# A change to a kernel

A Trainium2 kernel in raw Bass. Each change is traced through the code before it is run; then its result is given, and at the end why.

## The inputs

From the reference program:

~~~python
D_MODEL = 1024
BATCH = 1
SEQ = 512
DEPTH = 2
DEC_BATCH = 8
DEC_SEQ = 4
PAST_LEN = 2048
PAGE_SIZE = 128
HEAD_DIM = 64
N_HEADS_A = 6
D_A = N_HEADS_A * HEAD_DIM
D_B = 384
N_BLOCKS_B = 6
BLOCK_B = D_B // N_BLOCKS_B
N_HEADS_C = 4
DK_C = 64
DV_C = 64
D_C = N_HEADS_C * DV_C
D_MIX = D_A + D_B + D_C
DILATED_CONFIGS = ((128, 1), (512, 4), (2048, 16))
MAX_WINDOW = 2048
LOCAL_BLK = 128
CONV_W = 4
LRU_C = 8.0
MLSTM_CHUNK = 128
D_FF = 2816
D_PLE = 256
EPS = 1e-6
NEG = -1e30
SPLIT_SIZES = (D_A, D_A, D_A, D_B, D_B, D_C, D_C, D_C, D_C, N_HEADS_C, N_HEADS_C)
SPLIT_IDX = tuple(int(s) for s in np.cumsum(SPLIT_SIZES)[:-1])
N_IN = int(sum(SPLIT_SIZES))
kernel_name = "hybrid_dilated_rglru_mlstm_step"
~~~

The reference program's inputs, by name, type and shape:

~~~text
x_prompt: float32 [1, 512, 1024]
x_sample: float32 [8, 4, 1024]
cache_k: float32 [2, 8, 2048, 6, 64]
cache_v: float32 [2, 8, 2048, 6, 64]
state_conv: float32 [2, 8, 3, 384]
state_h: float32 [2, 8, 384]
state_C: float32 [2, 8, 4, 64, 64]
state_n: float32 [2, 8, 4, 64]
state_m: float32 [2, 8, 4]
p_prompt: float32 [2, 1, 512, 256]
p_sample: float32 [2, 8, 4, 256]
g_f1_pre: float32 [2, 1024]
w_f1_gate: float32 [2, 1024, 2816]
w_f1_up: float32 [2, 1024, 2816]
w_f1_down: float32 [2, 2816, 1024]
g_f1_post: float32 [2, 1024]
g_mix_pre: float32 [2, 1024]
w_in: float32 [2, 1024, 2952]
conv_w: float32 [2, 4, 384]
conv_b: float32 [2, 384]
w_rg_a: float32 [2, 6, 64, 64]
b_rg_a: float32 [2, 384]
w_rg_x: float32 [2, 6, 64, 64]
b_rg_x: float32 [2, 384]
lru_lambda: float32 [2, 384]
b_mlstm_i: float32 [2, 4]
b_mlstm_f: float32 [2, 4]
g_out_a: float32 [2, 384]
g_out_b: float32 [2, 384]
g_out_c: float32 [2, 256]
w_out: float32 [2, 1024, 1024]
g_mix_post: float32 [2, 1024]
g_f2_pre: float32 [2, 1024]
w_f2_gate: float32 [2, 1024, 2816]
w_f2_up: float32 [2, 1024, 2816]
w_f2_down: float32 [2, 2816, 1024]
g_f2_post: float32 [2, 1024]
g_ple_pre: float32 [2, 1024]
w_ple_gate: float32 [2, 1024, 1024]
w_ple_proj: float32 [2, 256, 1024]
g_ple_post: float32 [2, 1024]
~~~

## The kernel

This version passes the check below. Parts that the changes do not touch are left out, as marked.

~~~python
import numpy as np
from contextlib import ExitStack, contextmanager
import concourse.bass as bass
from concourse import mybir
F32 = mybir.dt.float32
F32R = mybir.dt.float32r
ALU = mybir.AluOpType
ACT = mybir.ActivationFunctionType
EXP_LN = "natural_log_exp_and_others"
P = 128
DEPTH, D, SEQ, NB, NT = 2, 1024, 512, 8, 4
TOK = SEQ + NB * NT
HALF = TOK // 2
DFF, HD, HA, HC, DB, DPLE = 2816, 64, 6, 4, 384, 256
KT = D // P
FT = DFF // P
W_BUF = 2048
KEYS = 512 + 384
KEYS_NEW = 16
KS = KEYS + KEYS_NEW
EPS = 1e-6
NEG = -1e30
# ... lines 23 to 28 stand in the diff
CH_D1 = CH_F1 + C_UP
CH_IN = CH_D1 + C_DOWN
CH_OUT = CH_IN + C_IN
CH_F2 = CH_OUT + C_OUT
CH_D2 = CH_F2 + C_UP
CH_PJ = CH_D2 + C_DOWN
CH_PG = CH_PJ + C_PJ
CHUNKS = CH_PG + C_PG
DOWN_BLOCKS = (8, 7, 7)
(G_F1PRE, G_F1POST, G_MIXPRE, G_MIXPOST, G_F2PRE, G_F2POST, G_PLEPRE, G_PLEPOST) = range(0, 64, 8)
CONV_W, CONV_B, B_RA, B_RX, LAM, G_A, G_B, G_C, B_I, B_F, NPAR = 64, 76, 79, 82, 85, 88, 91, 94, 96, 97, 98
D_HALF1, D_HALF2, D_SPNEG, D_SPPOS, ND = 0, 8, 16, 19, 22
K_ID, K_ONE, K_BLK = 0, 128, 256
K_PADD, K_PMUL = 384, 896
K_SADD = 1408
K_SMUL = K_SADD + KS
K_SELH = K_SMUL + KS
K_SEL2 = K_SELH + 512
K_RST = K_SEL2 + 256
NCONST = K_RST + TOK
S_CP, S_CS, S_HP, S_HS, NSB = 0, 9, 81, 84, 108
GELU_1 = 2.0 * (2.0 / np.pi) ** 0.5
# ... lines 51 to 58 left out
    def __init__(self, sem, per_layer, ahead=0, unit=1):
        self.sem, self.per, self.ahead, self.unit = sem, per_layer, ahead, unit
    def at(self, layer, n):
        return layer * (self.per * self.unit) + (n + self.ahead) * self.unit
# ... lines 63 to 67 left out
    def link(self, ins, hold=False):
        ins.then_inc(self.s.sem, 1)
        self.n += 1
        self.eng.wait_ge(self.s.sem, self.s.at(self.layer, self.n + self.f * self.per_turn))
        if hold:
            self.eng.nop(nofuse=True)
# ... lines 74 to 84 left out
def build(nc, I, O):
    x_in, weights, par, rgw, consts, pe_in = I["x"], I["weights"], I["par"], I["rgw"], I["consts"], I["pe"]
    ctx = ExitStack()
    with ctx:
        base = (nc.sbuf_base + 63) // 64 * 64
        here = [base]
        def place(name, shape, dt=F32, at=None):
            size = int(np.prod(shape[1:])) * 4
            offset = here[0] if at is None else at
            if at is None:
                here[0] += (size + 31) // 32 * 32
                assert here[0] <= nc.sbuf_usable_end, (name, here[0], nc.sbuf_usable_end)
            return nc.alloc_sbuf_tensor_at(name, shape, dt, offset=offset), offset, offset + (size + 31) // 32 * 32
        x, _, _ = place("x", [P, KT, 2, HALF])
        xh, a_xh, _ = place("xh", [P, KT, 2, HALF], F32R)
        xl, a_xl, e_xl = place("xl", [P, KT, 2, HALF], F32R)
        hh, a_h, _ = place("hh", [P, FT, 2, HALF], F32R)
        hl, _, e_h = place("hl", [P, FT, 2, HALF], F32R)
        raw, _, _ = place("raw", [P, 2, 8 * P])
        wh, _, _ = place("wh", [P, 2, 8 * P], F32R)
        wl, _, _ = place("wl", [P, 2, 8 * P], F32R)
        act_out, a_e, _ = place("act_out", [P, 2, 2, HALF])
        rstd, _, _ = place("rstd", [P, 2, HALF])
        acc, _, _ = place("acc", [P, 2, HALF])
        sq, a_sq, _ = place("sq", [P, 2, 2, HALF])
        tmp, a_tmp, _ = place("tmp", [P, 2, 2, HALF])
        con, _, _ = place("con", [P, NCONST])
        pc, _, _ = place("pc", [P, NPAR])
        dc, _, _ = place("dc", [P, ND])
        sp, _, _ = place("sp", [P, 5, 4])
        stat, _, _ = place("stat", [P, 3, 4])
        rg, _, _ = place("rg", [P, 2, 3, P])
        y_ff, _, _ = place("y_ff", [P, KT, 2, HALF], at=a_xl)
        z, _, a = place("z", [P, NZ, TOK], at=a_h)
        a_kv = a
        kv, _, e = place("kv", [P, 4, 7 * 384], at=a_kv)
        assert e <= e_h
        y_z, _, e = place("y_z", [P, KT, 2, HALF], at=a_h)
        pe_raw, _, e = place("pe_raw", [P, 2, 2, HALF], at=e)
        ph, _, e = place("ph", [P, 2, 2, HALF], F32R, at=e)
        pl, _, e = place("pl", [P, 2, 2, HALF], F32R, at=e)
        assert e <= e_h
        xc, _, e = place("xc", [P, 3, TOK], at=a_kv)
        gt, _, e = place("gt", [P, 3, 2, TOK], at=e)
        av, _, e = place("av", [P, 3, TOK], at=e)
        bv, _, e = place("bv", [P, 3, TOK], at=e)
        xs, _, e = place("xs", [P, 3, NB, 7], at=e)
        h0, _, e = place("h0", [P, 3, NB], at=e)
        sb_, _, e = place("sb", [P, NSB], at=e)
        ht, _, e = place("ht", [P, 3, NB], at=e)
        a_b2 = e
        rows, _, e = place("rows", [HC, 7, TOK], at=a_kv)
        LF, BR, GR, GG, MT, DW, FB = range(7)
        wi, _, e = place("wi", [P, 2, TOK], at=e)
        em, _, e = place("em", [P, 2, TOK], at=e)
        wt, _, e = place("wt", [P, HC, P], at=e)
        at_, _, e = place("at", [P, HC, P], at=e)
        gc, _, e = place("gc", [P, 5, HC], at=e)
        hc, _, e = place("hc", [P, 2, TOK], at=e)
        qw, _, e = place("qw", [P, 2, TOK], at=e)
        kw, _, e = place("kw", [P, HC, HD], at=e)
# ... lines 146 to 152 stand in the diff
        kc, _, e = place("kc", [P, 5, HC * HD], at=e)
        va, _, e = place("va", [P, 5, HC, HD + 1], at=e)
        cs, _, e = place("cs", [P, NB, 2, HD + 1], at=e)
# ... lines 156 to 161 stand in the diff
        assert e <= e_xl, (e, e_xl)
        pp, _, _ = place("pp", [P, 2, SEQ], at=a_e)
        ptp, _, _ = place("ptp", [P, 2, 4, P], at=a_sq)
        ps_, _, _ = place("psm", [P, KS], at=a_tmp)
        ge, _, e = place("ge", [P, 3, TOK], at=a_sq)
        gr, _, _ = place("gr", [P, 4, 2, HALF], at=a_kv)
        psum = ctx.enter_context(nc.psum_tensor("psum", [P, 8, 512], F32))
        def T(i):
            return psum[:, 2 * i:2 * i + 2, 0:HALF]
        ident, ones, blk = con[:, K_ID:K_ID + P], con[:, K_ONE:K_ONE + P], con[:, K_BLK:K_BLK + P]
        def signal(name, per_layer, ahead=0, unit=1):
            return Signal(ctx.enter_context(nc.semaphore(name)), per_layer, ahead, unit)
        loaded = [signal(f"chunk_loaded_{s}", CHUNKS // 2, 0, 16) for s in range(2)]
        hi = signal("chunk_hi_ready", CHUNKS)
        lo = signal("chunk_lo_ready", CHUNKS)
        part_used = signal("down_part_used", 4 * KT)
        const_loaded = signal("const_loaded", 0, 0, 16)
        x_loaded = signal("x_loaded", 0, 0, 16)
# ... lines 180 to 186 stand in the diff
        sc_stored = signal("memory_state_stored", 3, 0, 16)
        x_stored = signal("x_stored", 0, 0, 16)
        layer_done = signal("layer_done", 1)
        sq_ready = signal("square_ready", 64, 8)
        sq_added = signal("square_added", 28)
        sq_used = signal("x_square_used", 32)
        yn_ready = signal("normed_y_ready", 32)
        stat_done = signal("y_mean_square_done", 4)
        rstd_ready = signal("rstd_ready", 8)
        n_ready = signal("normed_ready", 5 * KT)
        nh_ready = signal("normed_hi_ready", 5 * KT)
        nl_ready = signal("normed_lo_ready", 5 * KT)
        xn_ready = signal("x_ready", 32)
        gate_done = signal("gate_done", 2 * FT)
        up_done = signal("up_done", 2 * FT)
        silu_ready = signal("silu_ready", 2 * FT)
        h_ready = signal("h_ready", 2 * FT, 2)
        hh_ready = signal("h_hi_ready", 2 * FT)
        hl_ready = signal("h_lo_ready", 2 * FT, 2)
        out_done = signal("out_tile_done", 3 * KT)
        y_ready = signal("y_ready", 3 * KT, 4)
        z_done = signal("z_tile_done", NZ)
        z_ready = signal("z_ready", NZ, 2)
# ... lines 210 to 230 left out
        b_done = signal("branch_done", 1)
        tm_done = signal("transposed", 11)
        tm_ready = signal("token_major_ready", 11)
        fb_ready = signal("forget_abs_ready", 1)
        fe_ready = signal("forget_log_ready", 1)
# ... lines 236 to 249 left out
        cu_done = signal("memory_update_done", 4 + NB)
        cu_ready = signal("memory_ready", 4 + NB)
        oc_ready = signal("output_gate_ready", 1)
# ... lines 253 to 271 left out
        kv_used = signal("kv_used", 16)
        gs_ready = signal("group_square_ready", 8)
        gst_done = signal("group_mean_done", 4)
        gr_ready = signal("group_rstd_ready", 4)
        block = ctx.enter_context(nc.Block())
        @block.sync
        def _(sy):
            sy.dma_start(con[:, :], consts).then_inc(const_loaded.sem, 16)
            for k in range(2):
                sy.dma_start(raw[:, k, :], weights[k]).then_inc(loaded[k].sem, 16)
            sy.dma_start(x[:], x_in).then_inc(x_loaded.sem, 16)
            with sy.Fori(0, DEPTH) as L:
                def chunks(first, count):
                    with sy.Fori(0, count // 2) as f:
                        for k in range(2):
                            sy.wait_ge(lo.sem, lo.at(L, first + k + 1) + f * 2)
                            sy.dma_start(raw[:, k, :], weights[L * CHUNKS + f * 2 + (first + k + 2)]) \
                              .then_inc(loaded[k].sem, 16)
                sy.wait_ge(layer_done.sem, L + 1)
                sy.dma_start(pc[:, :], par[L]).then_inc(par_loaded.sem, 16)
                sy.dma_start(rg[:], rgw[L]).then_inc(par_loaded.sem, 16)
                chunks(CH_F1, CH_IN + 2 - CH_F1)
# ... lines 294 to 320 stand in the diff
                sy.dma_start(pe_raw[:], pe_in[L]).then_inc(pe_loaded.sem, 16)
                chunks(CH_PJ, C_PJ + C_PG)
            sy.wait_ge(layer_done.sem, DEPTH + 1)
            sy.dma_start(O["x"], x[:]).then_inc(x_stored.sem, 16)
            sy.wait_ge(x_stored.sem, 16)
            sy.wait_ge(z_stored.sem, 16 * 2 * DEPTH)
            sy.wait_ge(sb_stored.sem, 16 * DEPTH)
            sy.wait_ge(sc_stored.sem, 16 * 3 * DEPTH)
            sy.wait_ge(loaded[0].sem, 16 * (CHUNKS // 2 * DEPTH + 1))
            sy.wait_ge(loaded[1].sem, 16 * (CHUNKS // 2 * DEPTH + 1))
        @block.tensor
        def _(pe):
            def mean_square(L, n):
                pe.wait_ge(sq_added.sem, sq_added.at(L, 7 * n + 7))
                for h in range(2):
                    ins = pe.matmul(T(0)[:, h, :], ones, acc[:, h, :], start=True, stop=True)
                ins.then_inc(stat_done.sem, 1)
            def x_mean_square(sq_base):
                for k in range(KT):
                    pe.wait_ge(sq_ready.sem, sq_base + (k + 1))
                    for h in range(2):
                        ins = pe.matmul(T(0)[:, h, :], ones, sq[:, k % 2, h, :], start=(k == 0), stop=(k == KT - 1))
# ... lines 343 to 394 left out
            def mix_tensor(pe, L):
# ... lines 396 to 420 left out
                for t in range(5):
                    n = P if t < 4 else 32
                    ins = pe.transpose(psum[0:n, 4, t * HC:(t + 1) * HC], rows[:, GR, t * P:t * P + n],
                                       ident[0:HC, 0:HC])
# ... lines 425 to 427 left out
                for w, row in enumerate((DW, MT)):
                    for c in range(2):
                        t = T(2 * w + c)
                        for h in range(2):
                            ins = pe.matmul(t[:, h, :], con[0:HC, K_SEL2 + c * P:K_SEL2 + (c + 1) * P],
                                            rows[:, row, h * HALF:(h + 1) * HALF], start=True, stop=True)
                        ins.then_inc(wb_done.sem, 1)
                pe.wait_ge(wb_ready.sem, wb_ready.at(L, 4))
                def spread_g(t):
# ... lines 437 to 439 left out
                    for h in range(HC):
                        ins = pe.matmul(psum[:, t % 2, h * P:h * P + n],
                                        con[0:HC, K_SELH + h * P:K_SELH + (h + 1) * P],
                                        rows[:, GG, t * P:t * P + n], start=True, stop=True)
                    ins.then_inc(gb_done.sem, 1)
                def qk(t):
                    n = P if t < 4 else 32
                    if t >= 2:
                        pe.wait_ge(at_ready.sem, at_ready.at(L, t - 1))
                        pe.nop(nofuse=True)
                    for h in (0, 2, 1, 3):
                        r = slice(HD * (h % 2), HD * (h % 2) + HD)
                        if h == 1:
                            steps.link(ins, hold=True)
                        ins = pe.matmul(psum[0:n, 2 + t % 2, h * P:h * P + n], z[r, ZKC + h // 2, t * P:t * P + n],
                                        z[r, ZQC + h // 2, t * P:t * P + n], start=True, stop=True)
                    ins.then_inc(sc_done.sem, 1)
                def read(t):
                    n = P if t < 4 else 32
                    if t >= 2:
                        pe.wait_ge(hc_ready.sem, hc_ready.at(L, t - 1))
                    pe.wait_ge(at_ready.sem, at_ready.at(L, t + 1))
                    if t == 1:
# ... lines 463 to 468 stand in the diff
                        for c in range(2):
                            h, r = 2 * c + p, slice(HD * p, HD * p + HD)
                            for den in range(2):
                                o = psum[r, 4 + t % 2, den * 256 + c * P:den * 256 + c * P + n]
                                w = va[0:n, t, h, 0:HD] if not den else con[0:n, K_ONE:K_ONE + HD]
                                ins = pe.matmul(o, w, at_[0:n, h, 0:n], start=True, stop=(t == 0))
                                if 1 <= t < 4:
                                    w = cp[r, c, 0:HD] if not den else cp[r, c, HD:HD + 1].to_broadcast([HD, HD])
                                    ins = pe.matmul(o, w, qw[r, c, t * P:t * P + n], start=False, stop=True)
                                if t == 4:
                                    for b in range(NB):
                                        w = (cs[r, b, c, 0:HD] if not den
                                             else cs[r, b, c, HD:HD + 1].to_broadcast([HD, HD]))
                                        k = den * 256 + c * P + NT * b
                                        ins = pe.matmul(psum[r, 4 + t % 2, k:k + NT], w,
                                                        qw[r, c, SEQ + NT * b:SEQ + NT * b + NT],
                                                        start=False, stop=(b == NB - 1))
                    ins.then_inc(nd_done.sem, 1)
                def update(t):
                    pe.wait_ge(kw_ready.sem, kw_ready.at(L, t + 1))
                    if t < 4:
                        if t >= 2:
                            pe.wait_ge(cu_ready.sem, cu_ready.at(L, t - 1))
                        for c in range(2):
                            ins = pe.matmul(psum[:, 6 + t % 2, c * 130:(c + 1) * 130], kw[:, 2 * c:2 * c + 2, :],
                                            va[:, t, 2 * c:2 * c + 2, :], start=True, stop=True)
                        ins.then_inc(cu_done.sem, 1)
                    else:
                        for b in range(NB):
                            pe.wait_ge(cu_ready.sem, cu_ready.at(L, 4 + b - 1))
                            for c in range(2):
                                ins = pe.matmul(psum[:, 6 + b % 2, c * 130:(c + 1) * 130],
                                                kwm[:, b, 2 * c:2 * c + 2, :], va[0:32, 4, 2 * c:2 * c + 2, :],
# ... lines 502 to 512 left out
                pe.wait_ge(cu_ready.sem, cu_ready.at(L, 4 + NB))
                def scores(u):
                    h, qb = u // 4, u % 4
                    r, n = slice(HD * (h % 2), HD * (h % 2) + HD), (qb + 1) * P
# ... lines 517 to 528 left out
                def values(u):
                    h, qb = u // 4, u % 4
                    r = slice(HD * (h % 2), HD * (h % 2) + HD)
# ... lines 532 to 534 left out
                    for kb in range(qb + 1):
                        ins = pe.matmul(psum[r, 6 + u % 2, 0:P], vt[:, kb, h * HD:(h + 1) * HD],
# ... lines 537 to 609 left out
            with pe.Fori(0, DEPTH) as L:
                steps = Steps(pe, pe_steps, L)
# ... lines 612 to 617 left out
                def z_tile(first, j, f=None):
                    more = 0 if f is None else f * 4
                    pe.wait_ge(z_ready.sem, z_ready.at(L, first + j - 1) + more)
                    pe.wait_ge(lo.sem, lo.at(L, CH_IN + first + j + 1) + more)
# ... lines 622 to 624 left out
                    ins.then_inc(z_done.sem, 1)
                with pe.Fori(0, Z_B // 4) as f:
                    for j in range(4):
                        z_tile(0, j, f)
                for j in range(4):
                    z_tile(Z_B, j)
                    if j < 3:
                        recurrent_gates(L, j)
                with pe.Fori(0, (NZ - Z_B) // 4 - 1) as f:
                    for j in range(4):
                        z_tile(Z_B + 4, j, f)
                pe.wait_ge(z_ready.sem, z_ready.at(L, NZ))
# ... lines 637 to 639 left out
                out_tiles(L, KT, CH_OUT, False)
# ... lines 641 to 672 left out
                steps.end()
        @block.scalar
        def _(act):
# ... lines 676 to 685 left out
            def inverse_rms(L, n):
# ... lines 687 to 690 left out
                steps.link(act.activation(rstd[:], T(0), ACT.Ln, bias=EPS, scale=1.0 / D))
                act.activation(rstd[:], rstd[:], ACT.Exp, scale=-0.5).then_inc(rstd_ready.sem, 1)
# ... lines 693 to 728 left out
            def recurrent_sigmoids(L, j):
                for i in range(2):
                    act.wait_ge(rg_done.sem, rg_done.at(L, 2 * j + i + 1))
                    b_ = pc[:, (B_RA, B_RX)[i] + j:(B_RA, B_RX)[i] + j + 1]
                    act.activation(gt[:, j, i, :].rearrange("p (h n) -> p h n", h=2), T(2 + i),
                                   ACT.Sigmoid, bias=b_).then_inc(rg_ready.sem, 1)
            def recurrent_scalar(L, step):
                if step == 0:
                    act.wait_ge(ge_in.sem, ge_in.at(L, 1))
                    act.activation(ge[:], ge[:], ACT.Sigmoid).then_inc(ge_out.sem, 1)
                elif step == 1:
                    act.wait_ge(dc_ready.sem, dc_ready.at(L, 1))
                    act.wait_ge(rg_ready.sem, rg_ready.at(L, 6))
                    for j in range(3):
                        ins = act.activation(bv[:, j, :], gt[:, j, 0, :], ACT.Tanh,
                                             scale=dc[:, D_SPPOS + j:D_SPPOS + j + 1])
                    ins.then_inc(ab_ready.sem, 1)
                elif step == 2:
                    for j in range(3):
                        ins = act.activation(av[:, j, :], gt[:, j, 0, :], ACT.Exp,
                                             scale=dc[:, D_SPNEG + j:D_SPNEG + j + 1])
                    ins.then_inc(ab_ready.sem, 1)
                elif step == 4:
                    act.wait_ge(bb_ready.sem, bb_ready.at(L, 1))
                    act.activation(bv[:], gt[:, :, 0, :], ACT.Sqrt).then_inc(bs_ready.sem, 1)
            def mix_scalar(L):
                act.wait_ge(z_done.sem, z_done.at(L, NZ))
                for u in range(11):
                    b = 4 + u % 4
                    act.wait_ge(tm_done.sem, tm_done.at(L, u + 1))
                    if u < 8 and u % 2 == 0:
                        act.copy(vt[:, u // 2, :], psum[:, b, 0:384]).then_inc(tm_ready.sem, 1)
                    elif u in (8, 9):
                        act.copy(vs[:, u - 8, :], psum[0:KEYS_NEW, b, 0:384]).then_inc(tm_ready.sem, 1)
                    else:
                        t, r = (u // 2, slice(0, P)) if u < 8 else (4, slice(0, 32))
# ... lines 765 to 775 stand in the diff
                        act.activation(dst[:, c, :].rearrange("p (h n) -> p h n", h=2), T(2 * w + c), ACT.Exp,
                                       scale=(1.0, -1.0)[w]).then_inc(wb_ready.sem, 1)
                act.wait_ge(gc_ready.sem, gc_ready.at(L, 1))
                for t in range(5):
                    n = P if t < 4 else 32
                    act.wait_ge(gb_done.sem, gb_done.at(L, t + 1))
                    if t:
                        act.wait_ge(kw_ready.sem, kw_ready.at(L, t))
                    for h in range(HC):
                        ins = act.activation(wt[0:n, h, 0:n], psum[0:n, t % 2, h * P:h * P + n], ACT.Exp,
                                             scale=-1.0, bias=gc[0:n, t, h:h + 1])
                    ins.then_inc(we_ready.sem, 1)
                for i in range(STEPS_A):
                    if i < 24:
                        act.wait_ge(mx_ready.sem, mx_ready.at(L, i + 1))
                        n = (i % 4 + 1) * P
                        act.activation(pp[:, i % 2, 0:n], pp[:, i % 2, 0:n], ACT.Exp, scale=SCALE,
                                       bias=stat[:, i % 2, 1:2]).then_inc(e_ready.sem, 1)
                    if 2 <= i < 26:
                        u = i - 2
                        n = (u % 4 + 1)
                        act.wait_ge(pt_done.sem, pt_done.at(L, u + 1))
# ... lines 798 to 801 left out
                    for g in range(2):
                        if i == S_MAX[g]:
                            act.wait_ge(smx_ready.sem, smx_ready.at(L, g + 1))
                            act.activation(ps_[:, :], ps_[:, :], ACT.Exp, scale=SCALE,
                                           bias=stat[:, 2, 1:2]).then_inc(se_ready.sem, 1)
# ... lines 807 to 819 left out
                act.wait_ge(sc_stored.sem, sc_stored.at(L, 3))
# ... lines 821 to 823 left out
                for n in range(4):
                    act.wait_ge(gst_done.sem, gst_done.at(L, n + 1))
                    steps.link(act.activation(gr[:, n], T(n), ACT.Ln, bias=EPS,
                                              scale=1.0 / (DB if n < 2 else HD)))
                    act.activation(gr[:, n], gr[:, n], ACT.Exp, scale=-0.5).then_inc(gr_ready.sem, 1)
# ... lines 829 to 835 left out
            act.preload_act_table_set(EXP_LN)
            with act.Fori(0, DEPTH) as L:
                steps = Steps(act, act_steps, L)
                act.wait_ge(lam_ready.sem, lam_ready.at(L, 1))
                act.activation(sp[:, 1, :], sp[:, 0, :], ACT.Exp, scale=-1.0).then_inc(lam_exp.sem, 1)
# ... lines 841 to 843 left out
                out_tiles(L, 0, CH_D1, 0, 0, y_ff)
                act.preload_act_table_set(EXP_LN)
                inverse_rms(L, 1)
                x_squares(L, 0)
                inverse_rms(L, 2)
                normed_hi(L, N_MIX)
                def z_tile(first, j, f=None):
                    act.wait_ge(z_done.sem, z_done.at(L, first + j + 1) + (0 if f is None else f * 4))
                    split(j % 2, loads(L, CH_IN + first + j, f, 4))
                    dst = z[:, first + j, :] if f is None else z[:, bass.ds(f * 4 + (first + j), 1), :]
                    dst = (dst.rearrange("p (h n) -> p h n", h=2) if f is None
                           else dst.rearrange("p k (h n) -> p (k h) n", h=2))
                    act.copy(dst, T(j % 2)).then_inc(z_ready.sem, 1)
                with act.Fori(0, Z_B // 4) as f:
                    for j in range(4):
                        z_tile(0, j, f)
                for j in range(4):
                    z_tile(Z_B, j)
                    if j < 3:
                        recurrent_sigmoids(L, j)
                    else:
                        recurrent_scalar(L, 0)
# ... lines 866 to 873 stand in the diff
                inverse_rms(L, 3)
                x_squares(L, 1)
                inverse_rms(L, 4)
                normed_hi(L, N_F2)
                gate_up(L, 1)
                out_tiles(L, 2 * KT, CH_D2, 1, 2, y_ff)
                act.wait_ge(pe_loaded.sem, pe_loaded.at(L, 1))
                act.copy(ph[:], pe_raw[:]).then_inc(p_ready.sem, 1)
                act.preload_act_table_set(EXP_LN)
                inverse_rms(L, 5)
                act.wait_ge(pj_done.sem, pj_done.at(L, 4))
                split(0, loads(L, CH_PJ))
                x_squares(L, 2)
                inverse_rms(L, 6)
                normed_hi(L, N_PLE)
                act.wait_ge(pj_done.sem, pj_done.at(L, KT))
                split(1, loads(L, CH_PJ + 1))
                act.preload_act_table(ACT.Sigmoid)
                for d in range(KT):
                    act.wait_ge(pg_done.sem, pg_done.at(L, d + 1))
                    split(d % 2, loads(L, CH_PG + d))
                    act.wait_ge(ye_ready.sem, ye_ready.at(L, d - 1))
                    act.activation(act_out[:, d % 2], T(d % 2), ACT.Sigmoid).then_inc(pg_ready.sem, 1)
                    act.wait_ge(ye_ready.sem, ye_ready.at(L, d + 1))
                    square(L, 3, d, y_z[:, d])
                act.preload_act_table_set(EXP_LN)
                inverse_rms(L, 7)
                x_squares(L, 3)
                steps.end()
        @block.vector
        def _(ve):
# ... lines 905 to 956 left out
            def prepare(L):
# ... lines 958 to 964 left out
                link = steps.link
# ... lines 966 to 978 left out
            def mix_vector(L):
                link = steps.link
                ve.wait_ge(z_ready.sem, z_ready.at(L, 3))
# ... lines 982 to 1000 left out
                ve.tensor_copy(sb_[:, S_CP:S_CS].rearrange("p (j t) -> p j t", j=3), z[:, 0:3, SEQ - 3:SEQ])
                ve.tensor_copy(sb_[:, S_CS:S_HP].rearrange("p (j b t) -> p j b t", j=3, b=NB), xs[:, :, :, 4:7])
                ve.wait_ge(z_ready.sem, z_ready.at(L, 6))
                gb = z[:, ZGB:ZGB + 3, :]
                link(ve.tensor_tensor(ge[:], gb, gb, ALU.mult))
                link(ve.tensor_scalar(ge[:], ge[:], float(GELU_3), float(GELU_1), ALU.mult, ALU.add))
                ve.tensor_tensor(ge[:], ge[:], gb, ALU.mult).then_inc(ge_in.sem, 1)
                ve.wait_ge(rg_ready.sem, rg_ready.at(L, 6))
                ve.tensor_tensor(xc[:], xc[:], gt[:, :, 1, :], ALU.mult)
                ve.wait_ge(ab_ready.sem, ab_ready.at(L, 2))
                link(ve.tensor_tensor(gt[:, :, 0, :], av[:], av[:], ALU.mult))
                ve.scalar_tensor_tensor(gt[:, :, 0, :], gt[:, :, 0, :], 1.0, bv[:], ALU.add, ALU.mult) \
                  .then_inc(bb_ready.sem, 1)
                ve.wait_ge(bs_ready.sem, bs_ready.at(L, 1))
                link(ve.tensor_tensor(bv[:], bv[:], xc[:], ALU.mult))
                for j in range(3):
                    ve.tensor_tensor_scan(gt[:, j, 1, 0:SEQ], av[:, j, 0:SEQ], bv[:, j, 0:SEQ], 0.0, ALU.mult, ALU.add)
                a_s, b_s, h_s = (v.rearrange("p j (b t) -> p j b t", t=NT)
                                 for v in (av[:, :, SEQ:TOK], bv[:, :, SEQ:TOK], gt[:, :, 1, SEQ:TOK]))
                for t in range(NT):
                    before = h0[:] if t == 0 else h_s[:, :, :, t - 1]
                    link(ve.tensor_tensor(ht[:], a_s[:, :, :, t], before, ALU.mult))
                    link(ve.tensor_tensor(h_s[:, :, :, t], ht[:], b_s[:, :, :, t], ALU.add))
                ve.tensor_copy(sb_[:, S_HP:S_HS].rearrange("p (j o) -> p j o", o=1), gt[:, :, 1, SEQ - 1:SEQ])
                ve.tensor_copy(sb_[:, S_HS:NSB].rearrange("p (j b) -> p j b", j=3), h_s[:, :, :, NT - 1])
                ve.wait_ge(ge_out.sem, ge_out.at(L, 1))
# ... lines 1027 to 1034 stand in the diff
                link(ve.tensor_scalar(R(FB), fg, pc[32:32 + HC, B_F:B_F + 1], None, ALU.add))
                ve.scalar_tensor_tensor(R(DW), R(FB), -1.0, R(FB), ALU.mult, ALU.max).then_inc(fb_ready.sem, 1)
                link(ve.memset(mp[:, 0:1], 0.0))
                ve.wait_ge(fe_ready.sem, fe_ready.at(L, 1))
                link(ve.scalar_tensor_tensor(R(LF), R(FB), 0.0, R(DW), ALU.min, ALU.subtract))
                link(ve.tensor_tensor_scan(R(BR), con[0:HC, K_RST:K_RST + TOK], R(LF), 0.0, ALU.mult, ALU.add))
                ve.scalar_tensor_tensor(R(GR), ig, pc[0:HC, B_I:B_I + 1], R(BR), ALU.add, ALU.subtract) \
                  .then_inc(row_ready.sem, 1)
                ve.wait_ge(row_ready.sem, row_ready.at(L, 1))
                for t in range(4):
                    c = slice(t * P, (t + 1) * P)
                    e = slice((t + 1) * P - 1, (t + 1) * P)
# ... lines 1047 to 1053 stand in the diff
                    before = m0[:] if t == 0 else gg_s[:, :, t - 1]
                    link(ve.tensor_tensor(gg_s[:, :, t], before, g_s[:, :, t], ALU.max))
                link(ve.tensor_tensor(R(MT), R(BR), R(GG), ALU.add))
# ... lines 1057 to 1062 stand in the diff
                ve.tensor_tensor(dw_s, m0b, gg_s, ALU.subtract).then_inc(row_ready.sem, 1)
                ve.wait_ge(gc_done.sem, gc_done.at(L, 1))
                ve.tensor_copy(gc[:, 0:4, :], psum[:, 4, 0:16].rearrange("p (t h) -> p t h", h=HC))
                ve.tensor_copy(gc[0:32, 4, :], psum[0:32, 4, 16:20]).then_inc(gc_ready.sem, 1)
                ve.wait_ge(wb_ready.sem, wb_ready.at(L, 4))
                ve.tensor_tensor(qw[:], z[:, ZQC:ZQC + 2, :], wi[:], ALU.mult).then_inc(qw_ready.sem, 1)
                def weigh(t):
                    n = P if t < 4 else 32
                    ve.wait_ge(wm_ready.sem, wm_ready.at(L, t + 1))
                    ve.wait_ge(sc_done.sem, sc_done.at(L, t + 1))
                    if t:
                        ve.wait_ge(nd_done.sem, nd_done.at(L, t))
                    ve.scalar_tensor_tensor(
                        at_[0:n, :, 0:n], psum[0:n, 2 + t % 2, :].rearrange("p (h n) -> p h n", h=HC)[:, :, 0:n],
                        SCALE, wt[0:n, :, 0:n], ALU.mult, ALU.mult).then_inc(at_ready.sem, 1)
                    k = kc[0:n, t, :].rearrange("p (h d) -> p h d", h=HC)
                    if t < 4:
                        if t:
                            ve.wait_ge(cu_done.sem, cu_done.at(L, t))
                        ve.tensor_tensor(kw[:], k, wt[:, :, P - 1:P].to_broadcast([P, HC, HD]), ALU.mult) \
                          .then_inc(kw_ready.sem, 1)
                    else:
                        for b in range(NB):
                            e = NT * b + NT - 1
                            ins = ve.tensor_tensor(kwm[:, b], k, wt[0:32, :, e:e + 1].to_broadcast([32, HC, HD]),
# ... lines 1088 to 1095 left out
                    link(ve.scalar_tensor_tensor(dn[:, :, 0:n], den, -1.0, em[:, :, c], ALU.mult, ALU.max))
                    link(ve.tensor_tensor(dn[:, :, 0:n], den, dn[:, :, 0:n], ALU.max))
                    link(ve.reciprocal(dn[:, :, 0:n], dn[:, :, 0:n]))
                    ve.tensor_tensor(hc[:, :, c], num, dn[:, :, 0:n], ALU.mult).then_inc(hc_ready.sem, 1)
                def update(t):
                    ve.wait_ge(cu_done.sem, cu_done.at(L, t + 1))
                    if t >= 1:
                        ve.wait_ge(cu_ready.sem, cu_ready.at(L, t))
                    for p in range(2):
                        r = slice(HD * p, HD * p + HD)
                        new = psum[r, 6 + t % 2, 0:260].rearrange("p (c n) -> p c n", c=2)[:, :, 65 * p:65 * p + 65]
                        if t == 0:
                            ins = ve.tensor_copy(cp[r], new)
                        else:
                            for c in range(2):
                                ins = ve.scalar_tensor_tensor(cp[r, c, :], cp[r, c, :],
                                                              wi[r, c, t * P + P - 1:t * P + P], new[:, c, :],
                                                              ALU.mult, ALU.add)
                    ins.then_inc(cu_ready.sem, 1)
                for t in range(4):
                    weigh(t)
                    finish(t)
# ... lines 1118 to 1123 stand in the diff
                                           last[:, :, c, :].to_broadcast([P, NB, HD + 1]), ALU.mult)
                link(ins)
                for b in range(NB):
                    ve.wait_ge(cu_done.sem, cu_done.at(L, 5 + b))
                    for p in range(2):
                        r = slice(HD * p, HD * p + HD)
                        new = psum[r, 6 + b % 2, 0:260].rearrange("p (c n) -> p c n", c=2)[:, :, 65 * p:65 * p + 65]
                        ins = ve.tensor_tensor(cs[r, b], cs[r, b], new, ALU.add)
                    ins.then_inc(cu_ready.sem, 1)
                ve.wait_ge(oc_ready.sem, oc_ready.at(L, 1))
                ve.wait_ge(hc_ready.sem, hc_ready.at(L, 5))
                ve.tensor_tensor(z[:, ZVC:ZVC + 2, :], hc[:], z[:, ZOC:ZOC + 2, :], ALU.mult).then_inc(c_done.sem, 1)
                def row_max(s, ready, out, scores, mask):
                    link(ve.tensor_tensor_reduce(out, scores, mask, 1.0, LOW, ALU.add, ALU.max, s[:, 0:1]))
                    ve.tensor_scalar(s[:, 1:2], s[:, 0:1], -SCALE, None, ALU.mult).then_inc(ready.sem, 1)
                def row_sum(s, ready, out, mask):
                    link(ve.tensor_tensor_reduce(out, out, mask, 1.0, 0.0, ALU.mult, ALU.add, s[:, 2:3]))
                    link(ve.reciprocal(s[:, 3:4], s[:, 2:3]))
                    ve.tensor_scalar(out, out, s[:, 3:4], None, ALU.mult).then_inc(ready.sem, 1)
                two = lambda v: v.rearrange("p (h n) -> p h n", h=2)
                ve.wait_ge(qz_ready.sem, qz_ready.at(L, 1))
                for c in range(3):
                    for p in range(2):
                        r = slice(HD * p, HD * p + HD)
# ... lines 1148 to 1153 left out
                for i in range(STEPS_A):
# ... lines 1155 to 1167 left out
                    if 3 <= i < 27:
                        u = i - 3
                        r = slice(HD * (u // 4 % 2), HD * (u // 4 % 2) + HD)
# ... lines 1171 to 1173 left out
                    for g in range(2):
# ... lines 1175 to 1188 left out
                        if i == S_OUT[g]:
                            ve.wait_ge(so_turned.sem, so_turned.at(L, g + 1))
                            for c in range(3):
                                for p in range(2):
                                    r = slice(HD * p, HD * p + HD)
# ... lines 1194 to 1210 left out
            with ve.Fori(0, DEPTH) as L:
                steps = Steps(ve, dve_steps, L)
# ... lines 1213 to 1245 left out
                steps.end()
        @block.gpsimd
        def _(po):
# ... lines 1249 to 1256 left out
            po.sem_inc(z_ready.sem, z_ready.ahead)
# ... lines 1258 to 1260 left out
            with po.Fori(0, DEPTH) as L:
                steps = Steps(po, pool_steps, L)
                lo_parts(L, CH_F1, CH_OUT - CH_F1)
                for t in range(5):
# ... lines 1265 to 1268 left out
                    causal = po.affine_select(out=w, in_=w, pattern=[[0, HC], [1, n]], compare_op=ALU.is_ge,
# ... lines 1270 to 1272 left out
                    else:
                        steps.link(causal, hold=True)
                        w = w.rearrange("p h (b t) -> p h b t", t=NT)
                        po.affine_select(out=w, in_=w, pattern=[[0, HC], [-NT, NB], [0, NT]],
                                         compare_op=ALU.is_ge, fill=0.0, base=0, channel_multiplier=1) \
                          .then_inc(wm_ready.sem, 1)
                po.wait_ge(cu_done.sem, cu_done.at(L, 4 + NB))
                po.nop(nofuse=True)
                po.memset(qbd[:], 0.0).then_inc(qz_ready.sem, 1)
                lo_parts(L, CH_OUT, CHUNKS - CH_OUT)
                steps.end()
# ... lines 1284 to 1286 left out
def constants():
# ... lines 1288 to 1299 left out
    rows = reached()
    for j in range(4):
        for r in range(24):
            t = r % 4
            n = np.concatenate([count(W_BUF + t - rows), np.zeros(KEYS_NEW, int)])
# ... lines 1305 to 1308 left out
    for h in range(HC):
        c[h, K_SELH + h * P:K_SELH + (h + 1) * P] = 1.0
        o = K_SEL2 + (h // 2) * P + (h % 2) * HD
        c[h, o:o + HD] = 1.0
# ... lines 1313 to 1317 left out
def lay_out(i):
    f32 = np.float32
    out = {}
    def feature_major(prompt, sample):
        a = np.concatenate([prompt.reshape(SEQ, -1), sample.reshape(NB * NT, -1)]).T
# ... lines 1323 to 1327 left out
    for l in range(DEPTH):
# ... lines 1329 to 1344 left out
        w[o + CH_IN:o + CH_IN + NZ] = s.reshape(KT, P, NZ, P).transpose(2, 1, 0, 3)
        for c0, name in ((CH_OUT, "w_out"), (CH_PG, "w_ple_gate")):
# ... lines 1347 to 1360 left out
    par[:, 0:HC, B_I] = i["b_mlstm_i"]
    par[:, 32:32 + HC, B_F] = i["b_mlstm_f"]
# ... lines 1363 to 1370 left out
    rows = reached()
    k = i["cache_k"][:, :, rows].reshape(DEPTH, NB, KEYS, 3, P)
    out["kc"] = k.transpose(0, 1, 4, 3, 2).reshape(DEPTH, NB, P, 3 * KEYS)
    v = i["cache_v"][:, :, rows].reshape(DEPTH, NB, 7, P, 384)
    out["vc"] = v.transpose(0, 1, 3, 2, 4).reshape(DEPTH, NB, P, 7 * 384)
    out["sconv"] = i["state_conv"].reshape(DEPTH, NB, 3, 3, P).transpose(0, 4, 3, 1, 2)
    out["sh"] = i["state_h"].reshape(DEPTH, NB, 3, P).transpose(0, 3, 2, 1)
    c = np.concatenate([i["state_C"], i["state_n"][..., None]], axis=-1)
    out["sc"] = c.reshape(DEPTH, NB, 2, 2, HD, HD + 1).transpose(0, 3, 4, 1, 2, 5).reshape(DEPTH, P, NB, 2, HD + 1)
    out["sm"] = i["state_m"].transpose(0, 2, 1)
    return {n: np.ascontiguousarray(a) for n, a in out.items()}
OUTPUTS = dict(x=(P, KT, 2, HALF), k=(DEPTH, P, 3, TOK), v=(DEPTH, P, 3, TOK), sb=(DEPTH, P, NSB),
               cp=(DEPTH, P, 2, HD + 1), cs=(DEPTH, P, NB, 2, HD + 1), m=(DEPTH, HC, 1 + NB))
def kernel(**inputs):
# ... lines 1385 to 1394 left out
    y_prompt, y_sample = y[None, :SEQ], y[SEQ:].reshape(NB, NT, D)
    def rows_of(a):
        t = a.transpose(0, 3, 2, 1).reshape(DEPTH, TOK, HA, HD)
        return t[:, None, :SEQ], t[:, SEQ:].reshape(DEPTH, NB, NT, HA, HD)
    k_prompt, k_sample = rows_of(o["k"])
    v_prompt, v_sample = rows_of(o["v"])
    s = o["sb"]
    conv_prompt = s[:, :, S_CP:S_CS].reshape(DEPTH, P, 3, 3).transpose(0, 3, 2, 1).reshape(DEPTH, 1, 3, DB)
    conv_sample = s[:, :, S_CS:S_HP].reshape(DEPTH, P, 3, NB, 3).transpose(0, 3, 4, 2, 1).reshape(DEPTH, NB, 3, DB)
    h_prompt = s[:, :, S_HP:S_HS].transpose(0, 2, 1).reshape(DEPTH, 1, DB)
    h_sample = s[:, :, S_HS:NSB].reshape(DEPTH, P, 3, NB).transpose(0, 3, 2, 1).reshape(DEPTH, NB, DB)
    cp = o["cp"].reshape(DEPTH, 2, HD, 2, HD + 1).transpose(0, 3, 1, 2, 4).reshape(DEPTH, 1, HC, HD, HD + 1)
    cs = o["cs"].reshape(DEPTH, 2, HD, NB, 2, HD + 1).transpose(0, 3, 4, 1, 2, 5).reshape(DEPTH, NB, HC, HD, HD + 1)
    m_prompt = o["m"][:, :, 0][:, None]
    m_sample = o["m"][:, :, 1:].transpose(0, 2, 1)
    out = (y_prompt, y_sample, k_prompt, v_prompt, k_sample, v_sample, conv_prompt, conv_sample,
           h_prompt, h_sample, cp[..., :HD], cs[..., :HD], cp[..., HD], cs[..., HD], m_prompt, m_sample)
    return tuple(np.ascontiguousarray(a) for a in out)
~~~

## The check

Each version is built for the chip and then run in the instruction-level simulator with its race detector on. The run must end, and the outputs must be finite and agree with the reference within bounds. A version can fail by a data race, a semaphore race, a deadlock, NaN or inf, wrong values, a read of memory that it has not written, or a refusal by the build. The simulator fills memory that was never written with NaN and refuses most reads of bytes that still belong to an earlier tile.

## Change 1, to the kernel above

~~~diff
--- before.py
+++ after.py
@@ -23,6 +23,7 @@
 LOW = -3.0e38
 SCALE = HD ** -0.5
 ZXB, ZGB, ZGATE, ZQC, ZKC, ZVC, ZOC, ZQ, ZK, ZV, NZ = 0, 3, 6, 7, 9, 11, 13, 15, 18, 21, 24
+Z_C = 20
 Z_B = 8
 C_UP, C_DOWN, C_IN, C_OUT, C_PJ, C_PG = 2 * FT, 3 * KT, NZ, KT, 2, KT
 CH_F1 = 0
@@ -146,7 +147,6 @@
         dn, _, e = place("dn", [P, 2, P], at=e)
         mp, _, e = place("mp", [HC, 8], at=e)
         m0, _, e = place("m0", [HC, NB], at=e)
-        mo, _, e = place("mo", [HC, 1 + NB], at=e)
         assert e <= e_h, (e, e_h)
         vt, _, e = place("vt", [P, 4, 384], at=a_xh)
         vs, _, e = place("vs", [KEYS_NEW, 2, 384], at=e)
@@ -156,6 +156,7 @@
         cp, _, e = place("cp", [P, 2, HD + 1], at=e)
         a_w = e
         kwm, _, e = place("kwm", [32, NB, HC, HD], at=a_w)
+        mo, _, e = place("mo", [HC, 1 + NB], at=e)
         assert e <= e_xl
         qbd, _, e = place("qbd", [P, NB, 3, 32], at=a_w)
         pts, _, e = place("pts", [P, 8, P], at=e)
@@ -180,7 +181,8 @@
         par_loaded = signal("par_loaded", 2, 0, 16)
         pe_loaded = signal("pe_loaded", 1, 0, 16)
         sb_loaded = signal("branch_state_loaded", 2, 0, 16)
-        sc_loaded = signal("memory_state_loaded", 2, 0, 16)
+        sc_loaded = signal("memory_state_loaded", 1, 0, 16)
+        m0_loaded = signal("memory_max_loaded", 1, 0, 16)
         kv_loaded = [signal(f"kv_loaded_{s}", 4, 0, 16) for s in range(4)]
         z_stored = signal("kv_rows_stored", 2, 0, 16)
         sb_stored = signal("branch_state_stored", 1, 0, 16)
@@ -294,27 +296,27 @@
                 sy.wait_ge(out_done.sem, out_done.at(L, KT))
                 sy.dma_start(xs[:, :, :, 0:3], I["sconv"][L]).then_inc(sb_loaded.sem, 16)
                 sy.dma_start(h0[:], I["sh"][L]).then_inc(sb_loaded.sem, 16)
-                chunks(CH_IN + 2, CH_OUT - CH_IN)
+                chunks(CH_IN + 2, Z_C)
+                sy.wait_ge(b_done.sem, b_done.at(L, 1))
+                sy.dma_start(O["sb"][L], sb_[:, :]).then_inc(sb_stored.sem, 16)
+                sy.dma_start(m0[:], I["sm"][L]).then_inc(m0_loaded.sem, 16)
+                chunks(CH_IN + 2 + Z_C, CH_OUT - CH_IN - Z_C)
                 sy.wait_ge(z_done.sem, z_done.at(L, NZ))
                 sy.dma_start(cs[:], I["sc"][L]).then_inc(sc_loaded.sem, 16)
                 sy.wait_ge(z_ready.sem, z_ready.at(L, NZ))
                 sy.dma_start(O["k"][L], z[:, ZK:ZK + 3, :]).then_inc(z_stored.sem, 16)
                 sy.dma_start(O["v"][L], z[:, ZV:ZV + 3, :]).then_inc(z_stored.sem, 16)
-                sy.wait_ge(b_done.sem, b_done.at(L, 1))
-                sy.dma_start(O["sb"][L], sb_[:, :]).then_inc(sb_stored.sem, 16)
-                sy.wait_ge(sb_stored.sem, sb_stored.at(L, 1))
-                sy.dma_start(m0[:], I["sm"][L]).then_inc(sc_loaded.sem, 16)
                 sy.wait_ge(c_done.sem, c_done.at(L, 1))
-                sy.dma_start(O["cp"][L], cp[:]).then_inc(sc_stored.sem, 16)
-                sy.dma_start(O["cs"][L], cs[:]).then_inc(sc_stored.sem, 16)
-                sy.dma_start(O["m"][L], mo[:]).then_inc(sc_stored.sem, 16)
-                sy.wait_ge(sc_stored.sem, sc_stored.at(L, 3))
                 for n in range(16):
                     g, what, j = n // 8, n % 8 // 4, n % 4
                     if n >= 4:
                         sy.wait_ge(kv_used.sem, kv_used.at(L, n - 3))
                     sy.dma_start(kv[:, n % 4, :], (I["kc"] if what == 0 else I["vc"])[L, 4 * g + j]) \
                       .then_inc(kv_loaded[n % 4].sem, 16)
+                    if n == 3:
+                        sy.dma_start(O["cp"][L], cp[:]).then_inc(sc_stored.sem, 16)
+                        sy.dma_start(O["cs"][L], cs[:]).then_inc(sc_stored.sem, 16)
+                        sy.dma_start(O["m"][L], mo[:]).then_inc(sc_stored.sem, 16)
                 chunks(CH_OUT + 2, CH_D2 - CH_OUT - 2)
                 chunks(CH_D2, C_DOWN)
                 sy.wait_ge(out_done.sem, out_done.at(L, 3 * KT))
@@ -463,6 +465,8 @@
                         pe.wait_ge(qw_ready.sem, qw_ready.at(L, 1))
                     if 1 <= t < 4:
                         pe.wait_ge(cu_ready.sem, cu_ready.at(L, t))
+                    if t == 4:
+                        pe.wait_ge(sc_loaded.sem, sc_loaded.at(L, 1))
                     for p in range(2):
                         if p and t:
                             steps.link(ins)
@@ -765,11 +769,6 @@
                         act.mul(kc[r, t, :], psum[r, b, 0:256], SCALE)
                         act.copy(va[r, t, :, 0:HD],
                                  psum[r, b, 256:512].rearrange("p (h d) -> p h d", h=HC)).then_inc(tm_ready.sem, 1)
-                act.activation(z[:, ZOC:ZOC + 2, :], z[:, ZOC:ZOC + 2, :], ACT.Sigmoid).then_inc(oc_ready.sem, 1)
-                act.preload_act_table_set(EXP_LN)
-                act.wait_ge(fb_ready.sem, fb_ready.at(L, 1))
-                steps.link(act.activation(rows[:, DW, :], rows[:, DW, :], ACT.Exp, scale=-1.0))
-                act.activation(rows[:, DW, :], rows[:, DW, :], ACT.Ln, bias=1.0).then_inc(fe_ready.sem, 1)
                 for w, dst in enumerate((wi, em)):
                     for c in range(2):
                         act.wait_ge(wb_done.sem, wb_done.at(L, 2 * w + c + 1))
@@ -866,8 +865,15 @@
                 for j in range(4, 9):
                     z_tile(Z_B, j)
                     recurrent_scalar(L, j - 3)
+                act.wait_ge(z_ready.sem, z_ready.at(L, ZOC + 2))
+                act.activation(z[:, ZOC:ZOC + 2, :], z[:, ZOC:ZOC + 2, :], ACT.Sigmoid).then_inc(oc_ready.sem, 1)
                 for j in range(9, NZ - Z_B):
                     z_tile(Z_B, j)
+                    if Z_B + j == Z_C + 2:
+                        act.preload_act_table_set(EXP_LN)
+                        act.wait_ge(fb_ready.sem, fb_ready.at(L, 1))
+                        steps.link(act.activation(rows[:, DW, :], rows[:, DW, :], ACT.Exp, scale=-1.0))
+                        act.activation(rows[:, DW, :], rows[:, DW, :], ACT.Ln, bias=1.0).then_inc(fe_ready.sem, 1)
                 mix_scalar(L)
                 normed_hi(L, N_OUT)
                 out_tiles(L, KT, CH_OUT, None, 1, y_z)
@@ -1027,8 +1033,7 @@
                 link(ve.tensor_tensor(gb, gb, ge[:], ALU.mult))
                 ve.tensor_tensor(gb, gb, gt[:, :, 1, :], ALU.mult).then_inc(b_done.sem, 1)
                 ve.wait_ge(b_done.sem, b_done.at(L, 1))
-                ve.wait_ge(z_ready.sem, z_ready.at(L, NZ))
-                link(ve.memset(va[:, :, :, HD:HD + 1], 1.0))
+                ve.wait_ge(z_ready.sem, z_ready.at(L, ZGATE + 1))
                 ve.wait_ge(sb_stored.sem, sb_stored.at(L, 1))
                 ig, fg = z[0:HC, ZGATE, :], z[32:32 + HC, ZGATE, :]
                 R = lambda i: rows[:, i, :]
@@ -1047,7 +1052,7 @@
                     link(ve.tensor_tensor_scan(rows[:, GG, c], rows[:, GR, c], rows[:, GR, c], mp[:, t:t + 1],
                                                ALU.max, ALU.max))
                     link(ve.tensor_tensor(mp[:, t + 1:t + 2], rows[:, BR, e], rows[:, GG, e], ALU.add))
-                ve.wait_ge(sc_loaded.sem, sc_loaded.at(L, 2))
+                ve.wait_ge(m0_loaded.sem, m0_loaded.at(L, 1))
                 g_s, gg_s, mt_s, dw_s = (rows[:, i, SEQ:TOK].rearrange("p (b t) -> p b t", t=NT)
                                          for i in (GR, GG, MT, DW))
                 for t in range(NT):
@@ -1057,6 +1062,8 @@
                 for t in range(4):
                     c = slice(t * P, (t + 1) * P)
                     ve.tensor_scalar(rows[:, DW, c], rows[:, GG, c], -1.0, mp[:, t:t + 1], ALU.mult, ALU.add)
+                ve.wait_ge(z_done.sem, z_done.at(L, NZ))
+                link(ve.memset(va[:, :, :, HD:HD + 1], 1.0))
                 ve.tensor_copy(mo[:, 0:1], mp[:, 4:5])
                 ve.tensor_copy(mo[:, 1:1 + NB], mt_s[:, :, NT - 1])
                 m0b = m0[:].rearrange("p (b o) -> p b o", o=1).to_broadcast([HC, NB, NT])
@@ -1118,6 +1125,7 @@
                     update(t)
                 weigh(4)
                 finish(4)
+                ve.wait_ge(sc_loaded.sem, sc_loaded.at(L, 1))
                 last = wi[:, :, SEQ:TOK].rearrange("p c (b t) -> p b c t", t=NT)[:, :, :, NT - 1:NT]
                 for c in range(2):
                     ins = ve.tensor_tensor(cs[:, :, c, :], cs[:, :, c, :],
~~~

### Trace

1. The diff, hunk by hunk.
   - `Z_C = 20` is added.
   - `mo` moves from the end of the `a_kv` region to just after `kwm` in the xh/xl region.
   - `sc_loaded` drops to one DMA per layer, and `m0_loaded` is new.
   - Sync splits the z-chunk loads 20 + 4. The `sb` store and `m0` load go between them, its waits on `sb_stored` and `sc_stored` go, and the cp/cs/m stores move behind kv load n = 3.
   - TensorE gains a wait on `sc_loaded` in `read(4)`.
   - ScalarE moves the output-gate Sigmoid to after z tile 16 and the forget Exp/Ln to after z tile 22.
   - VectorE starts its rows at `z_ready` ZGATE+1. The `va` memset moves behind a `z_done` wait, `m0_loaded` replaces `sc_loaded` 2, and a `sc_loaded` wait precedes the cs scaling.

2. `mo`, in bytes from `a_xh`. `vt` ends at 6144, `vs` 9216, `kc` 14336, `va` (5200, padded to 5216) 19552, `cs` 23712, `cp` 24256 = `a_w`, `kwm` 32448, `mo` 32512. `e_xl` is 2·17408 = 34816, so `assert e <= e_xl` holds. Does a later tenant at `a_w` touch `mo`? `qbd` takes 3072 and `pts` 4096, ending at `a_w` + 7168, below `mo` at `a_w` + 8192. The assert follows `pts` directly, so no third tenant stands there.

3. Is xl still in use when `mo` and `va` are written? `va` spans 14336 to 19552 and touches both halves. Before both writes stands `ve.wait_ge(z_done.sem, z_done.at(L, NZ))`. All 24 tiles' matmuls have then finished reading xh and xl.

4. `m0` now loads without waiting for the `sb` store. Does it land on `sb_`? From `a_kv`, branch B: `xc` 6528, `gt` 19584, `av` 26112, `bv` 32640, `xs` 33312, `h0` 33408, `sb_` 33856, `ht` 33952. Branch C: `rows` 15232, `wi` 19584, `em` 23936, `wt` 25984, `at_` 28032, `gc` 28128, `hc` 32480, `qw` 36832, `kw` 37856, `dn` 38880, `mp` 38912, `m0` 38944. `m0` lies at 38912, past all of branch B. The older hh/hl tenants are done, because sync passed `out_done.at(L, KT)`. `qw` does lie on `sb_`, but VectorE waits for `sb_stored` before any row, and `qw` comes later still.

5. Do early `rows` trample branch B? Bytes 0 to 15232 cover `xc` and part of `gt`. TensorE's reads of `xc` end in `rg_done`, then `rg_ready`. ScalarE's reads of `gt` end in `ab_ready` 2 and `bs_ready`. VectorE waits for all of these and then for its own `b_done`. The order stands. The gate row needs tile 6, and `z_ready.at(L, 7)` asks for seven copies plus the two ahead.

6. Chunk loads. `chunks(first, count)` loads chunk first+2+i after the lo count reaches first+i+1, that is after the lo of chunk first+i. The first call, first = CH_IN+2 and count 20, loads CH_IN+4 to CH_IN+23 in ten trips: trip 0 waits for counts CH_IN+3 and +4, trip 5 for +13 and +14, trip 9 for +21 and +22. The second, first = CH_IN+22 and count 4, loads +24 to +27 in two trips, with counts +23 to +26. The old single call loaded +4 to +27 with the same counts. CH_IN is 44 + 24 = 68, so slot parity holds on both calls.

7. Can the new waits close a cycle? The `loads` and `lo_parts` bodies are left out. The prologue of two chunks and the slot freed by `z_done` point to tile j splitting chunk j+2, and the old code already needed lo counts up to CH_IN+26 before `cs` and `m0` arrived.
   - Sync's first call needs the lo of chunk 21, split in tile 19.
   - It then waits for `b_done`, which needs ScalarE's step 4 (Sqrt), at j = 7, tile 15.
   - Tiles 20 and 21 split chunks 22 and 23, both in the first call.
   - Tile 22 splits chunk 24. Sync issues that load after `b_done` and the lo of chunk 22, from tile 20.
   - ScalarE then waits for `fb_ready`. VectorE gives it after `b_done`, `z_ready` 7 and `sb_stored`; sync issued that store before the second call. Nothing here needs tile 23.
   - VectorE's wait for `fe_ready` is answered before tile 23, and its `z_done` NZ wait needs only TensorE's tile 23.

   With the visible waits no cycle forms.

8. Does the condition fire? `Z_B + j == Z_C + 2` gives j = 14, inside range(9, 16), once. `fe_ready` and the ScalarE link occur once per layer as before.

9. Sigmoid on `z[:, ZOC:ZOC + 2, :]` reads tiles 13 and 14. `z_ready.at(L, 15)` covers both copies. VectorE reads the result only after `oc_ready`, and the k/v stores take ZK and ZV. Table choice: Copy is in every set by the Trainium skill's ScalarE page, and a pass puts a load before an activation that needs one. EXP_LN is set before Exp and Ln, with only copies, a multiply and Exp following in the printed part.

10. VectorE no longer waits for `z_ready` NZ. What relied on it? `qw` reads tiles 7 and 8 after `gc_done` and `wb_ready` 4. TensorE passed `pe.wait_ge(z_ready.sem, z_ready.at(L, NZ))` ahead of the transposes that lead to `gc_done`. The later reads follow that point.

11. The `va` ones column: is it written before its first reader? It is linked, and the second `row_ready`, `at_ready` and `kw_ready` all come later on VectorE. `read` waits for `at_ready` and `update` for `kw_ready`. ScalarE writes columns 0 to 63 only, so the bytes are disjoint.

12. `cs` arrival. `sc_loaded.at(L, 1)` is L·16 + 16, one DMA per layer, so only the full count meets it. TensorE waits for it before the t = 4 matmuls; VectorE waits before scaling. VectorE's overwrite stays after `finish(4)`, whose deciding wait is left out but unchanged by the diff. `m0` has its own semaphore, which also removes sharing between the two loads; the Trainium skill's DMA page warns that two DMAs in flight on one semaphore cannot be told apart before the full count.

13. Late stores. kv loads 0 to 3 fill 43008 bytes from `a_kv` straight after `c_done`, without the wait for the stores. Do they hit a store's source? `cp`, `cs` and `mo` now lie at or above `a_xh` + 19552, away from `a_kv`. All are written before `c_done`. `qbd` and `pts` start above `cp`. Rewriting xl waits on `act.wait_ge(sc_stored.sem, sc_stored.at(L, 3))`, which comes before `normed_hi(L, N_OUT)`. The stores are issued at n = 3, before the first `kv_used` wait, so that wait cannot starve. Readers of rows, `at_` and `hc` were fenced by `c_done` before too, since the removed wait concerned the stores only.

14. Semaphores across layers: `sb_stored` is waited by VectorE, `m0_loaded` by VectorE, `sc_stored` by ScalarE, each before that layer can end. The next layer's increments come after `layer_done` or `c_done`. The final sync waits still count 1, 3 and 2 stores per layer. Link counts per engine are unchanged.

15. Weighing. No step leaves a fault open. The riskiest new access is the `m0` load beside the running `sb` store, closed by the placement at 38912 against `sb_`'s end at 33856; next is `mo` in xl, closed by the `z_done` wait. What remains uncertain is the unseen chunk helpers around the new `fb_ready` wait. The forecast is that the version passes.

Verdict before the run: it passes the check (chance of passing: 87 in 100).

### Result

The version passed the check.

## Why change 1 passed

A near version read memory that it had not written, or went out of bounds:

~~~text
RuntimeError: Attempt to read data for sbuf tensor mo_104 (id: 61) accessed memory that's potentially conflicting with
  - kwm_101 (line 98, 
~~~

From that version to this one:

~~~diff
--- before.py
+++ after.py
@@ -157,8 +157,8 @@
         a_w = e
         kwm, _, e = place("kwm", [32, NB, HC, HD], at=a_w)
+        mo, _, e = place("mo", [HC, 1 + NB], at=e)
         assert e <= e_xl
         qbd, _, e = place("qbd", [P, NB, 3, 32], at=a_w)
         pts, _, e = place("pts", [P, 8, P], at=e)
-        mo, _, e = place("mo", [HC, 1 + NB], at=e)
         assert e <= e_xl, (e, e_xl)
         pp, _, _ = place("pp", [P, 2, SEQ], at=a_e)
~~~

The version holds because `mo` has bytes that no other tile uses between its writes and its store. VectorE fills it in `ve.tensor_copy(mo[:, 0:1], mp[:, 4:5])` and the next line, before `weigh(0)`. Sync stores it only after `c_done` and kv load n = 3. In between, `weigh(4)` writes all of `kwm`.

`kwm` has 8·4·64·4 = 8192 bytes at `a_w`. With `mo` placed right after it, `mo` starts at `a_w` + 8192. `qbd` (3072) and `pts` (4096) end at `a_w` + 7168, so they miss it too.

In the near version `mo` followed `pts`, at `a_w` + 7168. That is exactly where `kwm[:, 7]` begins, and `mo` needs 36 bytes, so its rows lay under `kwm`. The message names this pair: a read of `mo` conflicting with `kwm`. The read is likely `sy.dma_start(O["m"][L], mo[:])`, after `kwm` had taken the bytes.

The rule comes from the code (`place` with `at=a_w` lets tiles overlap) and the message (the simulator refuses such a read). On a chip the near version would likely store `kwm` values as the memory maximum; not run.

The trace in hindsight. The forecast was right. Step 2 decided it: "`kwm` 32448, `mo` 32512" puts `mo` behind `kwm`, and the end of `pts` at `a_w` + 7168 leaves it clear. One clause of step 9 is false: in the printed part not only copies, a multiply and Exp follow the load of `EXP_LN`, since `mix_scalar` also runs Ln on `gr`. That set holds Ln as well, so the step's conclusion stands. Recounted: the sums of steps 2 and 4, the chunk trips of step 6, tile 22 in step 8, and the 43008 bytes of step 13 all hold. Step 15 ranked the `m0` load above `mo` and named `z_done` for `mo`; the near run shows that its place relative to `kwm` was the tender point, which step 2 had closed. Step 7 rested partly on a guess about the left-out `loads` and `lo_parts`; the pass settles the doubt about `fb_ready`, since the run ended. Step 12 leaned on the left-out wait in `finish`.

To carry over. When a tile is moved into a region where several tiles share bytes through `at=`, compare its byte range with every tile on those bytes, whatever its base, that is written between its first write and its last read or is still to be read when it is written, not only with the tile placed just before it.
